# A change to a kernel

A Trainium2 kernel in raw Bass. Each change is traced through the code before it is run; then its result is given, and at the end why.

## The inputs

From the reference program:

~~~python
D_MODEL = 1024
BATCH = 1
SEQ = 128
DEPTH = 2
DEC_BATCH = 1
DEC_SEQ = 256
PAST_LEN = 128
GRID_W = 64
N_A_LAYERS = (DEPTH + 1) // 2
N_C_LAYERS = DEPTH // 2
MIX_W = D_MODEL
A_W = MIX_W // 2
HD_A = 64
H_A = A_W // HD_A
W_LORA = 64
A_LORA = 64
G_LORA = 128
A_COLS = 3 * A_W + 2 * W_LORA + 2 * A_LORA + G_LORA
B_W = MIX_W - A_W
H_B = 4
GD_B = B_W // H_B
CHUNK = 128
AB_COLS = A_COLS + 2 * B_W
CONV_W = 31
CONV_HALF = CONV_W // 2
N_KEYS = 128
N_EXPERTS = N_KEYS * N_KEYS
PEER_HEADS = 8
PEER_TOPK = 16
D_QUERY = 256
D_HALF = D_QUERY // 2
PEER_BLOCK = 128
EPS = 1e-6
LN_EPS = 1e-5
GN_EPS = 64e-5
kernel_name = 'hybrid_rwkv7_gmlp_conformer_peer_dit_step'
~~~

The reference program's inputs, by name, type and shape:

~~~text
x_prompt: float32 [1, 128, 1024]
x_sample: float32 [1, 256, 1024]
state_rwkv: float32 [1, 1, 2, 8, 64, 64]
c: float32 [1, 1024]
c_ctx: float32 [1024]
w_mod: float32 [2, 1024, 6144]
b_mod: float32 [2, 6144]
norm1: float32 [2, 1024]
norm2: float32 [2, 1024]
norm_f: float32 [1024]
w_in_ab: float32 [1, 1024, 2944]
mu_a: float32 [1, 1920]
w0: float32 [1, 2, 512]
w2: float32 [1, 2, 64, 512]
a0: float32 [1, 2, 512]
a2: float32 [1, 2, 64, 512]
g2: float32 [1, 128, 512]
k_k: float32 [1, 512]
k_a: float32 [1, 512]
r_k: float32 [1, 512]
lnx_g: float32 [1, 512]
lnx_b: float32 [1, 512]
lnv_g: float32 [1, 512]
lnv_b: float32 [1, 512]
w_s: float32 [1, 4, 128, 128]
b_s: float32 [1, 4, 128]
w_out_ab: float32 [1, 1024, 1024]
w_pw1: float32 [1, 1024, 2048]
b_pw1: float32 [1, 2048]
conv_k: float32 [1, 31, 1024]
conv_b: float32 [1, 1024]
lnc_g: float32 [1, 1024]
lnc_b: float32 [1, 1024]
w_pw2: float32 [1, 1024, 1024]
b_pw2: float32 [1, 1024]
w_query: float32 [2, 1024, 2048]
sub_keys: float32 [2, 2, 128, 128]
expert_u: float32 [2, 16384, 1024]
expert_v: float32 [2, 16384, 1024]
~~~

## The kernel

This version passes the check below. Parts that the changes do not touch are left out, as marked.

~~~python
from contextlib import ExitStack
import numpy as np
import concourse.bass as bass
from concourse import mybir
P = 128
D = 1024
DC = D // P
T_CTX, T_LAT = 128, 256
T = T_CTX + T_LAT
GROUPS = ((0, T_CTX), (T_CTX, T))
A_W = 512
HEAD = 64
NP_ = A_W // P
A_CH = 15
IN_CH = 23
CHUNK = 64
NCH = T // CHUNK
TS = T + 1
LAT0 = T_CTX + 1
CONV_W, HALO = 31, 15
# ... lines 21 to 29 stand in the diff
IN_SPLIT = 3
QT = 4
JQ = NK // QT
GRP = T // JQ
# ... lines 34 to 48 left out
SMALL = [
    ("ident", 128), ("mean_d", 128), ("iota", 128), ("zeros", 128), ("b_mod", 96), ("norm1", 16), ("norm2", 16),
    ("norm_f", 8), ("b_pw1", 16), ("conv_k", 8 * CONV_W), ("conv_b", 8), ("lnc_g", 8), ("lnc_b", 8), ("b_pw2", 8),
    ("sk", 2 * 2 * P), ("cvec", 16), ("sel", 4),
]
MIXER = [
    ("mean_p", 128), ("head_sum", 128), ("head_mean", 128), ("strict", 128), ("incl", 128), ("bands", 12 * 64),
    ("eye64", 64), ("keep", 2 * TS), ("pick", 128), ("mu", 15), ("w0", 8), ("a0", 8), ("k_k", 4), ("k_a", 4),
# ... lines 57 to 60 left out
def offsets(entries):
    at, out = 0, {}
    for name, n in entries:
        out[name] = (at, n)
        at += n
# ... lines 66 to 72 stand in the diff
    POS[_part] = _at
# ... lines 74 to 80 stand in the diff
START = [("q", j) for j in range(16)] + [("u", j) for j in range(JQ)]
N_START = len(START)
ROUTED = N_START - 3
PHASES = (
# ... lines 85 to 94 left out
        self.eng, self.sem, self.n = eng, sem, 0
# ... lines 96 to 136 left out
for _k, _d, _s in ((6, 0, 0), (7, 0, 2), (9, 1, 0)):
    for _q in range(4):
        MOD_STEP[RW_AT[(_d, "US"[_q % 2], _s + _q // 2)]] = (_k, _q)
for _k, _d, _s in ((6, 0, 2), (9, 1, 2)):
# ... lines 141 to 147 left out
def build_trunk(nc, x_t, small_d, mixer_d, w_tiles, e_u, e_v, y_t, s_new):
    ctx = ExitStack()
    with ctx:
        def sb(name, cols, dt=F32):
            return ctx.enter_context(nc.sbuf_tensor(name, [P, cols], dt))
        def sem(name):
            return ctx.enter_context(nc.semaphore(name))
        x_sb = sb("x_sb", DC * T)
        x3 = x_sb[:, :].rearrange("p (c t) -> p c t", t=T)
        ring = sb("ring", RING * D)
        small = sb("small", NSMALL)
        modv = sb("modv", 192)
        scale = sb("scale", 2 * 2 * 16)
        epsb = sb("epsb", 4)
        iota_h = sb("iota_h", P, F16)
        IN_AT = 20032
        MROW = D
        ARENA = 44096 - NMIXER - DC * T - 4
        with ExitStack() as mixers:
            h_sb = mixers.enter_context(nc.sbuf_tensor("h_sb", [P, DC * T + 4], F32))
            smallm = mixers.enter_context(nc.sbuf_tensor("smallm", [P, NMIXER], F32))
            arena = mixers.enter_context(nc.sbuf_tensor("arena", [P, ARENA], F32))
        with ExitStack() as parts:
            parts.enter_context(nc.sbuf_tensor("before_parts", [P, DC * T + 4 + NMIXER + IN_AT], F32))
            in_split = parts.enter_context(nc.sbuf_tensor("in_split", [P, IN_SPLIT * 2 * D], F32R))
            in_h = parts.enter_context(nc.sbuf_tensor("in_h", [P, 2 * DC * T], F32R))
        assert IN_AT + IN_SPLIT * 2 * D + 2 * DC * T <= ARENA - MROW
        in_hp = in_h[:, :].rearrange("p (x c t) -> p x c t", x=2, t=T)
        h3 = h_sb[:, 0:DC * T].rearrange("p (c t) -> p c t", t=T)
        split = sb("split", SPLIT * 2 * D, F32R)
# ... lines 178 to 190 left out
        bank = [halves[i // 4][:, i % 4 * 512:i % 4 * 512 + 512] for i in range(8)]
# ... lines 192 to 194 left out
        def sm(name, a=0, b=None):
            buf, at = (small, SM) if name in SM else (smallm, MX)
            o, n = at[name]
            return buf[:, o + a:o + (n if b is None else b)]
        def ar(o, n):
            assert o + n <= ARENA, (o, n)
            return arena[:, o:o + n]
# ... lines 202 to 207 stand in the diff
        tile_used = sem("split_tile_used")
        hi_ready = sem("tile_rounded")
        lo_ready = sem("tile_rest_ready")
        s_mixer = sem("mixer_consts_landed")
        row_ready = sem("mod_rows_evacuated")
# ... lines 213 to 230 left out
        mod_ready = sem("mod_scale_ready")
# ... lines 232 to 257 left out
        st_in = sem("stat_inputs")
        st_mm = sem("stat_products")
# ... lines 260 to 268 left out
        conv_act = sem("conv_activated")
        gm_norm = sem("gmlp_normed")
        out_used = sem("expert_out_added")
        res_done = sem("residual_added")
        ln_ready = sem("conv_inverse_root_ready")
        ln_spread = sem("conv_inverse_root_spread")
# ... lines 275 to 282 stand in the diff
        q_evac = sem("q_evacuated")
        s_mm = sem("scores_product")
        s_evac = sem("scores_evacuated")
        s_free = sem("scores_used")
# ... lines 287 to 298 left out
        sq3 = ar(0, 3072).rearrange("p (c t) -> p c t", t=T)
        root = ar(3072, T)
        rstd = ar(3072 + T, T)
        o = 0
        zs = ar(o, A_CH * TS).rearrange("p (c t) -> p c t", t=TS); o += A_CH * TS
        ZP = o
        zp = ar(o, A_CH * (TS + 2)).rearrange("p (c t) -> p c t", t=TS + 2)
        GM = ZP + A_CH * (TS + 2)
        gu = ar(GM, 4 * T).rearrange("p (c t) -> p c t", t=T)
        gv = ar(GM + 1536, 4 * T).rearrange("p (c t) -> p c t", t=T)
        gc = ar(GM + 3072, 4 * T).rearrange("p (c t) -> p c t", t=T)
        gs = ar(GM + 4608, 4 * T).rearrange("p (c t) -> p c t", t=T)
        gtok = ar(GM + 6144, 12 * P)
        yb = h_sb[:, 1540:1540 + 4 * T].rearrange("p (c t) -> p c t", t=T)
        kdsum = h_sb[:, 0:1540].rearrange("p (c t) -> p c t", t=TS)
        zshift = ar(GM + 7680, 2 * TS).rearrange("p (c t) -> p c t", t=TS)
        o = ZP
        def take(n):
            nonlocal o
            r = ar(o, n)
            o += n
            return r
        def c4(a):
            return a.rearrange("p (c t) -> p c t", t=TS)
# ... lines 323 to 327 left out
        xs_, us_ = ar(lt_o + 1536, 512), ar(lt_o + 1536 + 512, 512)
        tmp1, tmp2, tmp3 = (c4(ar(lt_o + i * 1540, 1540)) for i in range(3))
# ... lines 330 to 339 left out
        ya3 = ar(ZP + 1540, 4 * T)
        zc = ar(0, DC * NROW * ROWP).rearrange("p (c r t) -> p c r t", c=DC, t=ROWP)
        CO = DC * NROW * ROWP
        acc = ar(CO, DC * T).rearrange("p (c t) -> p c t", t=T)
        acq = ar(CO + 3072, DC * T).rearrange("p (c t) -> p c t", t=T)
        accs = ar(CO + 6144, DC * T).rearrange("p (c t) -> p c t", t=T)
        lroot = ar(CO + 9216 + T, T)
# ... lines 347 to 353 stand in the diff
        oh_i = hot_i[:, :].rearrange("p (s t i) -> p s t i", s=2, i=P)
        oh_j = hot_j[:, :].rearrange("p (t j) -> p t j", j=JQ)
        oh_g = hot_g[:, :].rearrange("p (t y j) -> p t y j", t=GRP, y=2)
        routeT = routes_t[:, :].rearrange("p (k t u) -> p k t u", t=T, u=2)
# ... lines 358 to 366 left out
        def take(n):
# ... lines 368 to 370 left out
            assert o <= 2 * QW
# ... lines 372 to 375 left out
        both = take(4096)
# ... lines 377 to 390 left out
        gsum = take(24).rearrange("p (b h k) -> p b h k", b=3, k=1)
        routes = take(3 * T).rearrange("p (k b x) -> p k b x", k=3, b=3)
        mrow = arena[:, ARENA - MROW:ARENA]
# ... lines 394 to 401 stand in the diff
            return bank[4 + g if g < 3 else 3]
        def norm_bufs(which):
            return ((sq3, h3, root, rstd), (psq, ph, proot, prstd), (fsq, ph, proot, prstd))[which]
        def row(a, m):
            return a[:, m, :].rearrange("p (r t) -> p r t", t=ROW)
        block = ctx.enter_context(nc.Block())
        @block.sync
        def _(sp):
            def put(n, src, free, count):
                if free is not None:
                    sp.wait_ge(free, count)
                sl = n % RING
                sp.dma_start(ring[:, sl * D:(sl + 1) * D], src).then_inc(w_land[sl], 16)
            def load(n, src):
                m = n - RING
                if m < 0:
                    put(n, src, None, 0)
                elif m < N_DENSE0:
                    put(n, src, dense_used, dense(m))
                elif m < POS["pw1"]:
                    put(n, src, lo_ready, m - N_DENSE0 + 1)
                elif m < POS["peer1"]:
                    put(n, src, dense_used, dense(m))
                else:
                    put(n, src, lo_ready, SEQ_TILES + m - POS["peer1"] + 1)
            def experts(l, wq):
                base = POS["peer%d" % l]
                E0 = SEQ_TILES * l
                for k, (kind, j) in enumerate(START):
                    load(base + k, w_tiles[wq + j] if kind == "q" else e_u[l, j])
                for first, uq, vq, _ in PHASES:
                    kinds = [(e_u, uq)] * (uq is not None) + [(e_v, vq)] * (vq is not None)
                    steps = 4 // len(kinds)
                    with sp.Fori(0, JQ // steps) as it:
                        for k in range(4):
                            src, q = kinds[k % len(kinds)]
                            j = val(it, steps, q * JQ + k // len(kinds))
                            put(base + first + k, src[l, bass.ds(j, 1), :, :].rearrange("o i d -> (o i) d"),
                                lo_ready, val(it, 4, E0 + first + k - RING + 1))
            sp.dma_start(small[:, :], small_d).then_inc(s_small, 16)
# ... lines 442 to 450 stand in the diff
                    sp.dma_start(smallm[:, half:], mixer_d[:, half:]).then_inc(s_mixer, 16)
            sp.wait_ge(rw_evV, RW_EV[RW_AT[(1, "S", 1)]][1])
            for d in range(2):
                sp.dma_start(s_new[d].rearrange("q p i -> p q i"), sm("s0", d * 256, (d + 1) * 256)
                             .rearrange("p (q i) -> p q i", i=HEAD)).then_inc(s_out, 16)
            experts(0, T_Q0)
            for n in range(POS["pw1"], POS["peer1"]):
                load(n, w_tiles[n - POS["pw1"] + T_PW1])
            experts(1, T_Q1)
            for c in range(0, DC, 2):
                sp.wait_ge(y_ready, c + 2)
                sp.dma_start(y_t.rearrange("(c p) t -> p c t", p=P)[:, c:c + 2], ph[:, c:c + 2]).then_inc(s_out, 16)
            sp.wait_ge(s_out, 16 * (2 + DC // 2))
        @block.gpsimd
        def _(pool):
            pool.memset(zp[:, :, 0:1], 0.0).then_inc(pool_init, 1)
            pool.memset(zp[:, :, T_CTX + 1:T_CTX + 2], 0.0).then_inc(pool_init, 1)
            pool.memset(zp[:, :, TS + 1:TS + 2], 0.0).then_inc(pool_init, 1)
            pool.memset(epsb[:, 0:1], EPS * (32.0 / D) ** 2).then_inc(pool_init, 1)
            pool.memset(epsb[:, 1:2], LN_EPS / 16).then_inc(pool_init, 1)
            pool.memset(epsb[:, 2:3], GN_EPS).then_inc(pool_init, 1)
            pool.memset(epsb[:, 3:4], LN_EPS * (32.0 / D) ** 2).then_inc(pool_init, 1)
            def rests(l):
                n0, e0 = POS["peer%d" % l], SEQ_TILES * l
                def rest(k, i=0):
                    r, p_ = (n0 + k) % RING, (e0 + k) % SPLIT
                    pool.wait_ge(hi_ready, val(i, 4, e0 + k + 1))
                    pool.tensor_tensor(split[:, (2 * p_ + 1) * D:(2 * p_ + 2) * D], ring[:, r * D:(r + 1) * D],
                                       split[:, 2 * p_ * D:(2 * p_ + 1) * D].bitcast(F32), ALU.subtract)\
# ... lines 480 to 487 left out
                with pool.Fori(0, POOL_TILES // 4 - 1) as it:
                    for k in range(4, 8):
                        rest(k, it)
            for m in range(IN_CH):
# ... lines 492 to 496 left out
                r, o = (POS["in"] + m) % RING * D, m % IN_SPLIT * 2 * D
                pool.wait_ge(in_hi, m + 1)
                pool.tensor_tensor(in_split[:, o + D:o + 2 * D], ring[:, r:r + D], in_split[:, o:o + D].bitcast(F32),
                                   ALU.subtract).then_inc(in_lo, 1)
# ... lines 501 to 525 stand in the diff
            def round_tile(l, e, it=None):
                n = POS["peer%d" % l] + e
                r, p_ = n % RING, (SEQ_TILES * l + e) % SPLIT
                i = 0 if it is None else it
                act.wait_ge(w_land[r], val(i, 16, 16 * (n // RING + 1)))
                act.wait_ge(tile_used, val(i, 4, SEQ_TILES * l + e + 1))
                act.activation(split[:, 2 * p_ * D:(2 * p_ + 1) * D], ring[:, r * D:(r + 1) * D], ACT.Copy)\
                   .then_inc(hi_ready, 1)
            def in_round(m):
                n = POS["in"] + m
                act.wait_ge(w_land[n % RING], 16 * (n // RING + 1))
                o = m % IN_SPLIT * 2 * D
                act.activation(in_split[:, o:o + D], ring[:, n % RING * D:(n % RING + 1) * D], ACT.Copy)\
                   .then_inc(in_hi, 1)
            def norm_act(l, which, ready=None, count=None):
                u = norm_n[0]
                norm_n[0] += 1
                sq3, h3, root = norm_bufs(which)[:3]
# ... lines 544 to 547 left out
                act.wait_ge(ss_ready, u + 1)
                act.activation(root[:, 0:TQ], bank[0][:, 0:TQ], ACT.Sqrt, bias=epsb[:, 0:1], scale=(32.0 / D) ** 2)\
                   .then_inc(rt_ready, 1)
                if (l, which) == (0, 0):
# ... lines 552 to 561 stand in the diff
                        for e in range(EARLY):
                            round_tile(l, e)
                    for c in range(DC):
                        act.wait_ge(xn_ready, DC * u + c + 1)
                        a, b = GROUPS[1]
                        act.activation(h3[:, c, a:b], sq3[:, c, a:b], ACT.Identity,
                                       scale=scale5[:, l, which, c, 1:2],
                                       bias=mod4[:, l, 24 * which + c, 1:2]).then_inc(h_ready, 1)
                        if (l, which) == (0, 0):
                            act.wait_ge(h_ready, c + 1)
                            act.activation(in_hp[:, 0, c], h3[:, c], ACT.Copy).then_inc(in_h_hi, 1)
                        if which == 1:
                            act.wait_ge(h_ready, DC * (2 * l + 1) + c + 1)
                            act.activation(hp4[:, 0, c], ph[:, c], ACT.Copy).then_inc(hi_h, 1)
# ... lines 576 to 581 left out
            for m in range(IN_CH):
                act.wait_ge(dense_used, dense(POS["in"] + m))
                if m + IN_SPLIT < IN_CH:
                    in_round(m + IN_SPLIT)
                ps = bank[m % 4]
                if m < A_CH:
                    st.mark(act.activation(zp[:, m, 1:1 + T_CTX], ps[:, 0:T_CTX], ACT.Copy))
                    act.activation(zp[:, m, 1 + LAT0:1 + TS], ps[:, T_CTX:T], ACT.Copy).then_inc(z_evac, 1)
                else:
                    dst = gu[:, m - 15, :] if m < 19 else gv[:, m - 19, :]
                    act.activation(dst, ps[:, 0:T], ACT.Copy).then_inc(z_evac, 1)
# ... lines 593 to 595 left out
            act.wait_ge(st_mm, 8)
            act.activation(gs[:, 0, :], bank[4][:, 0:T], ACT.Sqrt, bias=epsb[:, 1:2], scale=1.0 / 16).then_inc(st_rt, 1)
            for g in range(4):
                act.wait_ge(gm_t, g + 1)
                act.activation(gtok[:, g * T:(g + 1) * T], bank[g][:, 0:T], ACT.Copy).then_inc(gm_te, 1)
            mod_evac(2)
            act.wait_ge(zs_ready, A_CH)
# ... lines 603 to 607 left out
            mod_evac(3)
            act.wait_ge(kk_ss, 4)
            act.activation(tmp1[:, 0, :], bank[4][:, 0:TS], ACT.Sqrt).then_inc(kk_rt, 1)
            for d in range(2):
# ... lines 612 to 625 left out
                act.activation(rt_, tmp3, ACT.Exp, scale=-DECAY).then_inc(ex_ready, 1)
                act.activation(kt_, tmp3, ACT.Exp, scale=DECAY).then_inc(ex_ready, 1)
                act.wait_ge(lw_sum, 2 * d + 2)
                act.activation(at_, tmp1, ACT.Exp, scale=-DECAY).then_inc(ex_ready, 1)
                mod_evac((5, 8)[d])
                for j, (dd, name, g, e) in enumerate(RW_JOBS):
# ... lines 632 to 651 left out
                    if name in ("X", "U"):
                        w = 256 * len(SCAN[d][g])
                        act.activation(dst[:, 0:w], ps[:, 0:w], ACT.Copy).then_inc(rw_evA, 1)
                    else:
                        act.activation(dst, ps[:, :], ACT.Copy).then_inc(rw_evA, 1)
# ... lines 657 to 660 left out
            for p in range(4):
                act.wait_ge(st_mm, 12 + p + 1)
                act.activation(gmean[:, p, :], bank[4 + p][:, 0:TS], ACT.Sqrt, bias=epsb[:, 2:3]).then_inc(st_rt, 1)
            norm_act(0, 1, res_done, lambda c: c + 1)
            def peer_act(l):
# ... lines 666 to 668 left out
                for e, (kind, j) in enumerate(START):
                    act.wait_ge(tile_used, E0 + e + 1 + SPLIT)
                    if kind == "q":
                        if j >= 2:
                            act.wait_ge(s_mm, 16 * l + j - 1)
                        act.activation(q_sb[:, j % 2, :], bank[j % 2][:, 0:T], ACT.Copy).then_inc(q_evac, 1)
# ... lines 675 to 688 left out
                for first, uq, vq, gq_ in PHASES:
# ... lines 690 to 692 left out
                    def coef_hi(i, s):
                        v = val(i, steps, V0 + vq * JQ + s)
                        sl = s % 2
                        act.activation(cp4[:, sl, 0, :],
                                       buf4[:, vq % 2, bass.ds(val(i, steps, s), 1), :].rearrange("p o t -> p (o t)"),
                                       ACT.Copy).then_inc(chi, 1)
                    def body(i, last):
                        for s in range(steps):
                            e = first + w * s
                            if uq is not None:
# ... lines 703 to 705 left out
                                round_tile(l, e + SPLIT, it=i)
                                ub = 6 if vq is not None else (6, 5)[s % 2]
                                act.activation(buf4[:, uq % 2, bass.ds(val(i, steps, s), 1), :]
# ... lines 709 to 711 left out
                            if vq is not None:
                                if not (last and s == steps - 1):
                                    coef_hi(i, s + 1)
                                if not (last and vq == QT - 1):
                                    act.wait_ge(tile_used, val(i, 4, E0 + e + 1 + SPLIT))
                                    round_tile(l, e + SPLIT, it=i)
# ... lines 718 to 723 left out
                    with act.Fori(0, n - 1) as it:
                        body(it, False)
                    body(n - 1, True)
                for b in range(3):
                    for hf in range(2):
                        act.activation(otok[:, b, hf * 512:(hf + 1) * 512], bank[2 * b + hf][:, :], ACT.Copy)\
                           .then_inc(out_evac, 1)
            def scores(l, j):
# ... lines 732 to 734 left out
                act.activation(sc_sb[:, j % 2, :, :], bank[2 + j % 2][:, 0:T].rearrange("p (b k) -> p b k", k=P),
                               ACT.Copy).then_inc(s_evac, 1)
            peer_act(0)
            norm_act(1, 0, out_used, lambda c: 2 * c + 2)
            for m in range(8):
                act.wait_ge(dense_used, dense(POS["pw1"] + 2 * m + 1))
                act.activation(glug[:, m % 2, :], bank[2 * (m % 2) + 1][:, 0:T], ACT.Sigmoid,
                               bias=sm("b_pw1", 8 + m, 9 + m)).then_inc(glu_g, 1)
                act.wait_ge(glu_done, m + 1)
                act.activation(zc[:, m, 0, HALO + ROW:ROWP], zc[:, m, 1, HALO:2 * HALO], ACT.Copy)\
# ... lines 745 to 761 stand in the diff
            act.wait_ge(st_mm, 18)
            act.activation(lroot[:, 0:TQ], bank[5][:, 0:TQ], ACT.Sqrt, bias=epsb[:, 3:4], scale=(32.0 / D) ** 2)\
               .then_inc(st_rt, 1)
            for c in range(DC):
# ... lines 766 to 772 stand in the diff
                    act.wait_ge(res_done, DC + m - 1)
                act.activation(pw2t[:, m % 2, :], bank[m % 4][:, 0:T], ACT.Identity,
                               bias=sm("b_pw2", m, m + 1)).then_inc(pw2_ev, 1)
            norm_act(1, 1, res_done, lambda c: DC + c + 1)
            peer_act(1)
            norm_act(0, 2, out_used, lambda c: 16 + 2 * c + 2)
        @block.tensor
        def _(pe):
            norm_n = [0]
            def landed(n):
                pe.wait_ge(w_land[n % RING], 16 * (n // RING + 1))
            def wt(n, c):
                o = (n % RING) * D + c * P
                return ring[:, o:o + P]
            def norm_pe(which=0):
                sq3 = norm_bufs(which)[0]
                u = norm_n[0]
                norm_n[0] += 1
                for c in range(DC):
                    pe.wait_ge(sq_ready, DC * u + c + 1)
                    for g in range(4):
                        mm = pe.matmul(bank[0][32 * g:32 * g + 32, 0:TQ], sm("mean_d", 0, 32),
                                       sq3[:, c, TQ * g:TQ * g + TQ], start=(c == 0), stop=(c == DC - 1),
                                       skip_group_check=True)
                mm.then_inc(ss_ready, 1)
            def norm_spread(which=0):
                rstd = norm_bufs(which)[3]
# ... lines 800 to 805 left out
            def linear(n, out, rhs, ready=None, before=0):
                landed(n)
                for c in range(DC):
                    if ready is not None:
                        pe.wait_ge(ready, before + c + 1)
                    mm = pe.matmul(out, wt(n, c), rhs[c], start=(c == 0), stop=(c == DC - 1))
                mm.then_inc(dense_used, 1)
            hs = [h3[:, c, :] for c in range(DC)]
            pe.sem_inc(tok_mm, 2)
            pe.sem_inc(tile_used, SPLIT)
            pe.wait_ge(silc_ready, 1)
            def mod_step(k, q):
# ... lines 818 to 825 stand in the diff
                    landed(POS["mod%d" % k] + c)
                for c in (2 * q, 2 * q + 1):
                    n = POS["mod%d" % k] + c
                    for hf in range(2):
                        o = (n % RING) * D + hf * 512
                        g = 32 * (hf + 2 * (c % 2))
                        mm = pe.matmul(mod_bank(k)[g:g + 2, :], sil3[:, c, :], ring[:, o:o + 512],
                                       start=False, stop=True, skip_group_check=True)
                    mm.then_inc(dense_used, 1)
# ... lines 835 to 840 stand in the diff
                    pe.wait_ge(mod_added, k)
                for c in range(8):
                    o = MOD_COL + 2 * c
                    r, hf = (k % 2) * 512 + c % 4 * P, c // 4
                    mm = pe.matmul(bank[7][:, o:o + 2], mrow[:, r:r + P], sm("sel", 2 * hf, 2 * hf + 2),
# ... lines 846 to 855 stand in the diff
                    pe.wait_ge(z_evac, m - 3)
                pe.wait_ge(in_lo, m + 1)
                for c in range(DC):
                    if m == 0:
                        pe.wait_ge(in_h_lo, c + 1)
                    for x, y in PARTS:
                        o = (m % IN_SPLIT * 2 + x) * D + c * P
                        mm = pe.matmul(bank[m % 4][:, 0:T], in_split[:, o:o + P], in_hp[:, y, c, :],
                                       start=(c == 0 and x == 0 and y == 0), stop=(c == DC - 1 and x == 1))
                mm.then_inc(dense_used, 1)
            pe.wait_ge(z_evac, IN_CH)
            pe.wait_ge(s_mixer, 32)
            for g in range(4):
                pe.matmul(bank[g][:, 0:T], sm("mean_p"), gv[:, g, :], start=True, stop=True).then_inc(st_mm, 1)
            for g in range(4):
                pe.wait_ge(act_ready, g + 1)
                pe.matmul(bank[4][32 * g:32 * g + 32, 0:T], sm("mean_p", 0, 32), gs[:, g, :], start=True, stop=True,
                          skip_group_check=True).then_inc(st_mm, 1)
            pe.wait_ge(st_in, 4)
            mod_step(2, 0)
# ... lines 876 to 879 left out
            for g in range(4):
                pe.wait_ge(gm_norm, g + 1)
                for b in range(3):
                    mm = pe.transpose(bank[g][:, b * P:(b + 1) * P], gc[:, g, b * P:(b + 1) * P], sm("ident"))
                mm.then_inc(gm_t, 1)
                if g < 3:
                    mod_step(2, g + 1)
            for g in range(4):
                pe.wait_ge(gm_te, g + 1)
                pe.matmul(half_bank(g)[:, 0:T].rearrange("p (b t) -> p b t", t=P), sm("keep", 1, 2)[0:1].to_broadcast([1, P]),
                          sm("b_s", g * P, (g + 1) * P)[0:1].unsqueeze(1).to_broadcast([1, 3, P]), start=True,
                          stop=False, skip_group_check=True)
                for b in range(3):
                    mm = pe.matmul(half_bank(g)[:, b * P:(b + 1) * P], gtok[:, g * T + b * P:g * T + (b + 1) * P],
                                   sm("w_sT", g * P, (g + 1) * P), start=False, stop=True, skip_group_check=True)
                mm.then_inc(gm_mm, 1)
                if g == 1:
                    mod_turn(2)
                if g == 2:
                    mod_step(3, 0)
            for q in range(1, 4):
                mod_step(3, q)
            pe.wait_ge(act_ready, 7)
            pe.wait_ge(gm_ev, 4)
            for p in range(4):
                pe.matmul(bank[4][32 * p:32 * p + 32, 0:TS], sm("head_sum", 48, 80), tmp2[:, p, :], start=True,
                          stop=True, skip_group_check=True).then_inc(kk_ss, 1)
            mod_turn(3)
# ... lines 908 to 913 left out
            for d in range(2):
# ... lines 915 to 943 left out
                for j, (dd, name, g, e) in enumerate(RW_JOBS):
# ... lines 945 to 959 left out
                    if name in ("X", "U", "S", "Y"):
                        s = g
                        for ci, (chain, c) in enumerate(SCAN[d][s]):
                            which = 0 if chain == "lat" else 1
# ... lines 964 to 1040 left out
            for p in range(4):
                pe.matmul(bank[p][:, 0:TS], sm("head_mean"), ysum[:, p, :], start=True, stop=True).then_inc(st_mm, 1)
            pe.wait_ge(act_ready, 8)
            for p in range(4):
                pe.matmul(bank[4 + p][:, 0:TS], sm("head_mean"), gq[:, p, :], start=True, stop=True)\
                  .then_inc(st_mm, 1)
            pe.wait_ge(sc_ready, 3)
            for p in range(4):
                pe.matmul(bank[p][:, 0:TS], sm("head_sum"), tmp0[:, p, :], start=True, stop=True).then_inc(kk_ss, 1)
# ... lines 1050 to 1059 left out
            for m in range(RING):
# ... lines 1061 to 1065 left out
                mm.then_inc(dense_used, 1)
# ... lines 1067 to 1072 left out
            def peer_pe(l):
# ... lines 1074 to 1116 left out
                for first, uq, vq, gq_ in PHASES:
# ... lines 1118 to 1147 left out
                    def values(e, sl):
                        for b in range(3):
                            for hf in range(2):
                                for x, y in PARTS:
                                    mm = pe.matmul(bank[2 * b + hf][:, :], cp4[:, sl, x, b * P:(b + 1) * P],
                                                   part(e, y, hf * 512, (hf + 1) * 512), start=False, stop=True,
                                                   skip_group_check=True)
                        mm.then_inc(tile_used, 1)
                    def body(i):
                        for s in range(steps):
# ... lines 1158 to 1172 left out
                            elif gq_ is not None:
# ... lines 1174 to 1176 left out
                    with pe.Fori(0, JQ // steps) as it:
                        body(it)
                pe.wait_ge(out_evac, 6 * l + 6)
                for c in range(DC):
                    if c >= 2:
                        pe.wait_ge(out_used, 16 * l + 2 * c - 2)
                    for b in range(3):
                        mm = pe.transpose(bank[6 + c % 2][:, b * P:(b + 1) * P], otok[:, b, c * P:(c + 1) * P],
                                          sm("ident"))
                    mm.then_inc(out_t, 1)
            peer_pe(0)
            norm_pe()
            norm_spread()
# ... lines 1190 to 1195 stand in the diff
                    if m >= 2:
# ... lines 1197 to 1209 stand in the diff
                    mm = pe.matmul(bank[5][32 * g:32 * g + 32, 0:TQ], sm("mean_d", 0, 32),
                                   acq[:, c, TQ * g:TQ * g + TQ], start=(c == 0), stop=(c == DC - 1),
                                   skip_group_check=True)
            mm.then_inc(st_mm, 1)
            pe.wait_ge(ln_ready, 1)
            for g in range(4):
# ... lines 1216 to 1229 stand in the diff
            peer_pe(1)
            norm_pe(2)
            norm_spread(2)
        @block.vector
        def _(dve):
# ... lines 1235 to 1239 left out
            def bc(ap, shape):
                return ap.to_broadcast(shape)
            def norm_inverse(which):
                root, rstd = norm_bufs(which)[2:]
# ... lines 1244 to 1246 left out
            def norm_dve(l, which):
                sq3, h3 = norm_bufs(which)[:2]
                final = which == 2
                if (l, which) != (0, 0):
                    norm_inverse(which)
# ... lines 1252 to 1257 left out
                dve.wait_ge(mod_ready, 2 * l + which + 1)
                a, b = GROUPS[0]
                first = st.n
                for c in range(DC + 1):
                    if c < DC:
                        st.mark(dve.tensor_tensor(quarters(sq3[:, c, :]), quarters(x3[:, c, :]), spread, ALU.mult))
                    if c >= 1:
                        dve.wait_ge(v_step, first + c)
                        dve.tensor_scalar(h3[:, c - 1, a:b], sq3[:, c - 1, a:b], scale5[:, l, which, c - 1, 0:1],
                                          mod4[:, l, 24 * which + c - 1, 0:1], ALU.mult, ALU.add)\
                           .then_inc(xn_ready, 1)
            def mod_add(k):
                dve.wait_ge(row_mm, k + 1)
                o = MOD_COL
                dve.tensor_tensor(modv[:, 16 * k:16 * k + 16].rearrange("p (c g) -> p c g", g=2),
                                  bank[7][:, o:o + 16].rearrange("p (c g) -> p c g", g=2),
                                  sm("b_mod", 8 * k, 8 * k + 8).unsqueeze(2).to_broadcast([P, 8, 2]), ALU.add)\
                   .then_inc(mod_added, 1)
                dve.wait_ge(mod_added, k + 1)
                l, n = k // 6, k % 6 // 3
                if k % 3 == 1:
                    dve.scalar_tensor_tensor(
                        scale5[:, l, n], mod4[:, l, 24 * n + 8:24 * n + 16], 1.0,
                        sm("norm%d" % (n + 1), 8 * l, 8 * l + 8).unsqueeze(2).to_broadcast([P, 8, 2]),
                        ALU.add, ALU.mult).then_inc(mod_ready, 1)
# ... lines 1283 to 1296 left out
            for g in range(4):
                dve.wait_ge(st_mm, g + 1)
# ... lines 1299 to 1301 left out
            for g in range(4):
                dve.wait_ge(gm_spread, g + 1)
                st.link(dve.tensor_tensor(gc[:, g, :], gc[:, g, :], spread_bank(g)[:, 0:T], ALU.mult))
                dve.tensor_scalar(gc[:, g, :], gc[:, g, :], sm("lnv_g", g, g + 1), sm("lnv_b", g, g + 1),
                                  ALU.mult, ALU.add).then_inc(gm_norm, 1)
# ... lines 1307 to 1311 left out
            dve.wait_ge(zs_ready, A_CH)
# ... lines 1313 to 1324 left out
            for d in range(2):
# ... lines 1326 to 1366 left out
                for j, (dd, name, g, e) in enumerate(RW_JOBS):
# ... lines 1368 to 1386 left out
                    elif name == "D0":
                        dve.wait_ge(lt_ready, 18 * d + g + 1)
                        st.mark(dve.tensor_tensor(grp(dm), ps3, eye, ALU.add))
                        dve.tensor_tensor(grp(dT), grp(em), eye, ALU.add).then_inc(rw_evV, 1)
                        dve.wait_ge(rw_evV, RW_EV[j][1])
                        dve.tensor_tensor(grp(em), grp(ltm), band(1), ALU.mult).then_inc(lt_ready, 1)
                    elif name[:2] == "GT":
                        lev = LEVELS.index(int(name[2:]))
                        dve.tensor_tensor(grp(dT), grp(dT), ps3, ALU.add).then_inc(rw_evV, 1)
                        if lev + 1 < len(LEVELS):
                            dve.tensor_tensor(grp(em), grp(ltm), band(lev + 2), ALU.mult).then_inc(lt_ready, 1)
                    elif name == "S":
                        s = g
                        n = len(SCAN[d][s])
                        for ci, (chain, c) in enumerate(SCAN[d][s]):
                            which = 0 if chain == "lat" else 1
# ... lines 1403 to 1436 left out
            for p in range(4):
                dve.wait_ge(st_mm, 8 + p + 1)
# ... lines 1439 to 1441 left out
            for p in range(4):
                dve.wait_ge(kk_ss, 4 + p + 1)
                dve.tensor_tensor(rt_[:, p, :], zs[:, 8 + p, :], bank[p][:, 0:TS], ALU.mult).then_inc(bonus_read, 1)
# ... lines 1445 to 1465 left out
            for m in range(8):
                dve.wait_ge(dense_used, dense(POS["out"] + m))
# ... lines 1468 to 1489 left out
            def peer_dve(l):
# ... lines 1491 to 1544 left out
                for first, uq, vq, gq_ in PHASES:
# ... lines 1546 to 1582 left out
                    def gate_half(i, s, h):
# ... lines 1584 to 1590 left out
                        dst = buf4[:, gq_ % 2, :, bass.ds(val(i, steps * GRP, s * GRP + h * GRP // 2), GRP // 2)]
                        dve.tensor_reduce(total, cols, AX, ALU.add).then_inc(sum_ready, 1)
# ... lines 1593 to 1595 left out
                    def body(i, last):
                        for s in range(steps):
# ... lines 1598 to 1611 left out
                            if gq_ is not None:
                                gb = 7 if (vq is not None) else (7, 4)[s % 2]
                                dve.wait_ge(tok_mm, val(i, steps, M0 + gq_ * JQ + s + 3))
                                dst = buf4[:, gq_ % 2, :, bass.ds(val(i, steps * GRP, s * GRP), GRP)]
# ... lines 1616 to 1630 left out
                    with dve.Fori(0, n - 1) as it:
                        body(it, False)
# ... lines 1633 to 1640 left out
            def conv(m, i, t):
                out = row((acc, accs)[t % 2], m)
                dve.wait_ge(conv_tap, val(i, TAP_ROUND, m * DVE_TAPS + t - 1))
                dve.scalar_tensor_tensor(out, zc[:, m, :, bass.ds(val(i, TAP_ROUND, t), ROW)],
# ... lines 1645 to 1654 stand in the diff
                    zc[:, m, :, HALO:HALO + ROW], bank[2 * (m % 2)][:, 0:T].rearrange("p (r t) -> p r t", t=ROW),
                    sm("b_pw1", m, m + 1), glug[:, m % 2, :].rearrange("p (r t) -> p r t", t=ROW),
                    ALU.add, ALU.mult).then_inc(glu_done, 1)
                if m >= 2:
                    conv_join(m - 2)
                dve.wait_ge(halo_done, 2 * m + 2)
                dve.tensor_scalar(row(acc, m), zc[:, m, :, 0:ROW], sm("conv_k", m, m + 1), sm("conv_b", m, m + 1),
                                  ALU.mult, ALU.add).then_inc(conv_tap, 1)
# ... lines 1663 to 1683 stand in the diff
                residual(1, 16, m, pw2t[:, m % 2, :], None).then_inc(res_done, 1)
            dve.wait_ge(res_done, 16)
            norm_dve(1, 1)
            peer_dve(1)
            dve.wait_ge(out_used, 32)
            norm_dve(0, 2)
def _constants():
    c = {}
    c["ident"] = np.eye(P)
    c["mean_d"] = np.full((P, P), 1.0 / D)
# ... lines 1694 to 1709 left out
    keep = np.ones((2, TS))
# ... lines 1711 to 1722 left out
def _tiles(w):
    n = w.shape[1] // P
    return w.reshape(DC, P, n, P).transpose(2, 1, 0, 3).reshape(n, P, D)
def kernel(**inputs):
# ... lines 1727 to 1729 left out
    sm = _constants()
# ... lines 1731 to 1739 left out
        sm[k] = _cols(a[k][0])
# ... lines 1741 to 1754 left out
    small, mixer = (np.ascontiguousarray(cc([sm[k] for k, _ in part], 1)) for part in (SMALL, MIXER))
    pw1 = _tiles(a["w_pw1"][0])
    pw1 = pw1.reshape(2, 8, P, D).transpose(1, 0, 2, 3).reshape(16, P, D)
    mod = [a["w_mod"][l].reshape(DC, P, 6, D).transpose(2, 0, 1, 3).reshape(48, P, D) for l in range(2)]
# ... lines 1759 to 1775 left out
~~~

## The check

Each version is built for the chip and then run in the instruction-level simulator with its race detector on. The run must end, and the outputs must be finite and agree with the reference within bounds. A version can fail by a data race, a semaphore race, a deadlock, NaN or inf, wrong values, a read of memory that it has not written, or a refusal by the build. The simulator fills memory that was never written with NaN and refuses most reads of bytes that still belong to an earlier tile.

## Change 1, to the kernel above

~~~diff
--- before.py
+++ after.py
@@ -21,9 +21,9 @@
 ROW = 64
 NROW = T // ROW
 ROWP = ROW + 2 * HALO
-DVE_TAPS = 19
-POOL_TAPS = CONV_W - DVE_TAPS
-TAP_STEP, TAP_ROUND = 4, 4
+DVE_TAPS = 24
+PE_TAPS = CONV_W - DVE_TAPS
+TAP_ROUND = 4
 NK = 128
 RING = 4
 SPLIT = 4
@@ -66,7 +66,8 @@
     return out, at
 SM, NSMALL = offsets(SMALL)
 MX, NMIXER = offsets(MIXER)
-STREAM = [("mod0", DC), ("mod1", DC), ("in", IN_CH)] + [("mod%d" % _k, DC) for _k in range(2, 10)] + [
+HEAD_T = 2 * DC
+STREAM = [("in", IN_CH)] + [("mod%d" % _k, DC) for _k in range(2, 10)] + [
     ("out", 8), ("peer0", SEQ_TILES), ("pw1", 16), ("mod10", DC), ("mod11", DC), ("pw2", 8), ("peer1", SEQ_TILES)]
 POS, _at = {}, 0
 for _part, _n in STREAM:
@@ -74,7 +75,7 @@
     _at += _n
 N_DENSE0 = POS["peer0"]
 N_DENSE = POS["peer1"] - SEQ_TILES
-T_Q0, T_PW1, T_Q1 = N_DENSE0, N_DENSE0 + 16, N_DENSE + 16
+T_Q0, T_PW1, T_Q1 = HEAD_T + N_DENSE0, HEAD_T + N_DENSE0 + 16, HEAD_T + N_DENSE + 16
 EARLY = 2
 def dense(n):
     return n + 1 - (SEQ_TILES if n >= POS["pw1"] else 0)
@@ -202,6 +203,8 @@
         mod4 = modv[:, :].rearrange("p (l c g) -> p l c g", l=2, g=2)
         scale5 = scale[:, :].rearrange("p (l n c g) -> p l n c g", l=2, n=2, g=2)
         s_x = sem("x_landed")
+        head_land = [sem("head_tiles_landed%d" % i) for i in range(HEAD_T // 2)]
+        head_rows = sem("head_mod_rows")
         s_small = sem("small_landed")
         w_land = [sem("w_landed%d" % i) for i in range(RING)]
         dense_used = sem("dense_tile_used")
@@ -275,8 +278,8 @@
         glu_g = sem("glu_gate_ready")
         glu_done = sem("glu_done")
         conv_tap = sem("conv_taps_added")
-        prod_ready = sem("conv_products_ready")
-        pool_tap = sem("conv_products_added")
+        diag_ready = sem("conv_diagonals_ready")
+        tap_mm = sem("conv_tap_products")
         conv_done = sem("conv_chunks_done")
         halo_done = sem("halo_done")
         pw2_ev = sem("pw2_evacuated")
@@ -347,7 +350,7 @@
         lrstd = ar(CO + 9216 + 2 * T, T)
         glug = ar(CO + 9216 + 3 * T, 2 * T).rearrange("p (c t) -> p c t", t=T)
         pw2t = ar(CO + 9216 + 5 * T, 2 * T).rearrange("p (c t) -> p c t", t=T)
-        prod = ar(CO + 9216 + 7 * T, 2 * POOL_TAPS * T).rearrange("p (s w t) -> p s w t", s=2, t=T)
+        diag = ar(CO + 9216 + 7 * T, DC * PE_TAPS * P).rearrange("p (m w c) -> p m w c", m=DC, c=P)
         buf4 = gated[:, :].rearrange("p (w j t) -> p w j t", w=2, t=T)
         def pairs(ap):
             return ap.rearrange("p t (c u) -> p t c u", u=2)
@@ -394,8 +397,17 @@
         silc = sm("cvec")
         sil3 = silc.rearrange("p (c g) -> p c g", g=2)
         nil = sm("zeros").bitcast(BF16)
+        def head_tile(i):
+            if i < 4:
+                return smallm[:, i * D:(i + 1) * D]
+            if i < 7:
+                return h_sb[:, (i - 4) * D:(i - 3) * D]
+            if i == 7:
+                return ar(3072 + 2 * T, D)
+            return ar(ZP + A_CH * (TS + 2) + (i - 8) * D, D)
+        assert ZP + A_CH * (TS + 2) + DC * D <= IN_AT
         def mod_bank(k):
-            return bank[2 + k if k < 2 else 7 if k < 10 else 6]
+            return bank[2 + k if k < 2 else 7 if k < 10 else (5, 2)[k - 10]]
         def half_bank(p):
             return bank[4 + p if p < 3 else 0]
         def spread_bank(g):
@@ -442,9 +454,11 @@
             xd = x_t.rearrange("(c p) t -> p c t", p=P)
             for c in (0, 4):
                 sp.dma_start(x3[:, c:c + 4], xd[:, c:c + 4]).then_inc(s_x, 16)
+            for i in range(HEAD_T):
+                sp.dma_start(head_tile(i), w_tiles[i]).then_inc(head_land[i // 2], 16)
             half = NMIXER // 2
             for n in range(N_DENSE0):
-                load(n, w_tiles[n])
+                load(n, w_tiles[HEAD_T + n])
                 if n == POS["in"] + 4:
                     sp.dma_start(smallm[:, 0:half], mixer_d[:, 0:half]).then_inc(s_mixer, 16)
                 if n == POS["in"] + 6:
@@ -501,25 +515,16 @@
             rests(0)
             pool.wait_ge(h_ready, 24)
             pool.memset(zc[:, :, :, :], 0.0).then_inc(pool_init, 1)
-            for m in range(DC):
-                pool.wait_ge(prod_ready, POOL_TAPS * (m + 1))
-                pr = prod[:, m % 2]
-                q = POOL_TAPS // 4
-                pool.tensor_tensor(pr[:, 0:2 * q], pr[:, 0:2 * q], pr[:, 2 * q:4 * q], ALU.add).then_inc(pool_tap, 1)
-                pool.wait_ge(pool_tap, 4 * m + 1)
-                pool.tensor_tensor(pr[:, 0:q], pr[:, 0:q], pr[:, q:2 * q], ALU.add).then_inc(pool_tap, 1)
-                pool.wait_ge(pool_tap, 4 * m + 2)
-                pool.tensor_tensor(pr[:, 0], pr[:, 0], pr[:, 1], ALU.add).then_inc(pool_tap, 1)
-                pool.wait_ge(pool_tap, 4 * m + 3)
-                pool.tensor_tensor(acq[:, m, :], pr[:, 0], pr[:, 2], ALU.add).then_inc(pool_tap, 1)
             rests(1)
         @block.scalar
         def _(act):
             st = Steps(act, a_step)
             norm_n = [0]
             def mod_evac(k):
-                act.wait_ge(dense_used, dense(POS["mod%d" % k] + 7))
-                if k >= 2:
+                if k < 2:
+                    act.wait_ge(head_rows, k + 1)
+                else:
+                    act.wait_ge(dense_used, dense(POS["mod%d" % k] + 7))
                     act.wait_ge(row_mm, k - 1)
                 act.activation(mrow[:, (k % 2) * 512:(k % 2 + 1) * 512], mod_bank(k)[:, :], ACT.Copy)\
                    .then_inc(row_ready, 1)
@@ -552,10 +557,10 @@
                     mod_evac(0)
                     mod_evac(1)
                 if which < 2:
-                    act.wait_ge(mod_ready, 2 * l + which + 1)
                     if (l, which) == (0, 0):
                         for m in range(IN_SPLIT):
                             in_round(m)
+                    act.wait_ge(mod_ready, 2 * l + which + 1)
                     if which == 1 and l == 0:
                         act.wait_ge(s_out, 32)
                     if which == 1:
@@ -745,17 +750,12 @@
                    .then_inc(halo_done, 1)
                 act.activation(zc[:, m, 1, 0:HALO], zc[:, m, 0, ROW:HALO + ROW], ACT.Copy).then_inc(halo_done, 1)
                 act.wait_ge(halo_done, 2 * m + 2)
-                if m >= 2:
-                    act.wait_ge(pool_tap, 4 * m - 4)
-                with act.Fori(0, POOL_TAPS // TAP_STEP) as it:
-                    for t in range(TAP_STEP):
-                        w = DVE_TAPS + t
-                        act.activation(prod[:, m % 2, bass.ds(it * TAP_STEP + t, 1), :].rearrange(
-                                           "p o (r t) -> p (o r) t", t=ROW),
-                                       zc[:, m, :, bass.ds(it * TAP_STEP + w, ROW)], ACT.Copy,
-                                       scale=small[:, bass.ds(it * (DC * TAP_STEP) + (SM["conv_k"][0] + DC * w + m),
-                                                              1)]).then_inc(prod_ready, 1)
+                for w in range(PE_TAPS):
+                    k = DC * (DVE_TAPS + w) + m
+                    act.activation(diag[:, m, w, :], sm("ident"), ACT.Copy, scale=sm("conv_k", k, k + 1))\
+                       .then_inc(diag_ready, 1)
             mod_evac(10)
+            mod_evac(11)
             for c in range(DC):
                 act.wait_ge(st_in, 6 + c)
                 act.activation(acq[:, c, :], accs[:, c, :], ACT.Square).then_inc(act_ready, 1)
@@ -766,7 +766,6 @@
                 act.wait_ge(st_in, 14 + c)
                 act.activation(h3[:, c, :], accs[:, c, :], ACT.Silu, scale=sm("lnc_g", c, c + 1),
                                bias=sm("lnc_b", c, c + 1)).then_inc(conv_act, 1)
-            mod_evac(11)
             for m in range(8):
                 act.wait_ge(dense_used, dense(POS["pw2"] + m))
                 if m >= 2:
@@ -818,8 +817,8 @@
                 if q == 0:
                     if 2 <= k < 10:
                         pe.wait_ge(mod_added, k)
-                    elif k >= 10:
-                        pe.wait_ge(row_ready, k)
+                    elif k == 11:
+                        pe.wait_ge(glu_done, 8)
                     pe.matmul(mod_bank(k)[:, :], nil[:, 0:P], nil.unsqueeze(1).to_broadcast([P, 2, 2 * P]),
                               start=True, stop=True)
                 for c in (2 * q, 2 * q + 1):
@@ -835,6 +834,18 @@
             def mod_rows(k):
                 for q in range(4):
                     mod_step(k, q)
+            def head_mod_rows(k):
+                pe.matmul(mod_bank(k)[:, :], nil[:, 0:P], nil.unsqueeze(1).to_broadcast([P, 2, 2 * P]),
+                          start=True, stop=True)
+                for c in range(DC):
+                    if c % 2 == 0:
+                        pe.wait_ge(head_land[(DC * k + c) // 2], 32)
+                    for hf in range(2):
+                        g = 32 * (hf + 2 * (c % 2))
+                        mm = pe.matmul(mod_bank(k)[g:g + 2, :], sil3[:, c, :],
+                                       head_tile(DC * k + c)[:, hf * 512:(hf + 1) * 512],
+                                       start=False, stop=True, skip_group_check=True)
+                mm.then_inc(head_rows, 1)
             def mod_turn(k):
                 pe.wait_ge(row_ready, k + 1)
                 if k >= 1:
@@ -846,10 +857,10 @@
                                    start=True, stop=True)
                 mm.then_inc(row_mm, 1)
             norm_pe()
-            mod_rows(0)
-            mod_rows(1)
+            head_mod_rows(0)
             norm_spread()
             mod_turn(0)
+            head_mod_rows(1)
             mod_turn(1)
             for m in range(IN_CH):
                 if m >= 4:
@@ -1190,6 +1201,16 @@
             def mean(c):
                 pe.wait_ge(conv_done, c + 1)
                 return pe.matmul(bank[4][:, 0:T], sm("mean_d"), acc[:, c, :], start=(c == 0), stop=(c == DC - 1))
+            def taps(m):
+                pe.wait_ge(halo_done, 2 * m + 2)
+                pe.wait_ge(diag_ready, PE_TAPS * (m + 1))
+                if m >= 2:
+                    pe.wait_ge(conv_done, m - 1)
+                for w in range(PE_TAPS):
+                    t = DVE_TAPS + w
+                    mm = pe.matmul(bank[6 + m % 2][:, 0:T].rearrange("p (r t) -> p r t", t=ROW), diag[:, m, w, :],
+                                   zc[:, m, :, t:t + ROW], start=(w == 0), stop=(w == PE_TAPS - 1))
+                mm.then_inc(tap_mm, 1)
             pe.wait_ge(out_used, 16)
             for m in range(8):
                 for w in range(2):
@@ -1197,13 +1218,24 @@
                         pe.wait_ge(glu_done, m - 1)
                     linear(POS["pw1"] + 2 * m + w, bank[2 * (m % 2) + w][:, 0:T], hs,
                            h_ready if m == w == 0 else None, 2 * DC)
+                if m == 7:
+                    mod_step(10, 0)
+                    mod_step(10, 1)
+                if m >= 1:
+                    taps(m - 1)
                 if m >= 3:
                     mean(m - 3)
-            pe.wait_ge(glu_done, 7)
-            mod_rows(10)
-            for c in range(DC - 3, DC):
-                mm = mean(c)
-            mm.then_inc(st_mm, 1)
+            mod_step(10, 2)
+            mod_step(10, 3)
+            taps(DC - 1)
+            mod_step(11, 0)
+            mod_step(11, 1)
+            mean(5)
+            mod_step(11, 2)
+            mean(6)
+            mod_step(11, 3)
+            mean(7).then_inc(st_mm, 1)
+            mod_turn(10)
             for c in range(DC):
                 pe.wait_ge(act_ready, 9 + c)
                 for g in range(4):
@@ -1216,14 +1248,11 @@
                 mm = pe.matmul(bank[g][:, 0:TQ], sm("mean_d")[32 * g:32 * g + 32],
                                lrstd[32 * g:32 * g + 32, 0:TQ], start=True, stop=True)
             mm.then_inc(ln_spread, 1)
-            mod_turn(10)
-            mod_rows(11)
-            pe.wait_ge(conv_act, 8)
             mod_turn(11)
             for m in range(8):
                 if m >= 4:
                     pe.wait_ge(pw2_ev, m - 3)
-                linear(POS["pw2"] + m, bank[m % 4][:, 0:T], hs)
+                linear(POS["pw2"] + m, bank[m % 4][:, 0:T], hs, conv_act if m == 0 else None)
             norm_pe(1)
             norm_spread(1)
             pe.wait_ge(res_done, 16)
@@ -1645,10 +1674,11 @@
                                          small[:, bass.ds(val(i, DC * TAP_ROUND, SM["conv_k"][0] + DC * t + m), 1)],
                                          out, ALU.mult, ALU.add).then_inc(conv_tap, 1)
             def conv_join(m):
-                dve.wait_ge(pool_tap, 4 * (m + 1))
+                dve.wait_ge(tap_mm, m + 1)
                 dve.wait_ge(conv_tap, DVE_TAPS * (m + 1))
                 st.link(dve.tensor_tensor(acc[:, m, :], acc[:, m, :], accs[:, m, :], ALU.add))
-                dve.tensor_tensor(acc[:, m, :], acc[:, m, :], acq[:, m, :], ALU.add).then_inc(conv_done, 1)
+                dve.tensor_tensor(acc[:, m, :], acc[:, m, :], bank[6 + m % 2][:, 0:T], ALU.add)\
+                   .then_inc(conv_done, 1)
             for m in range(DC):
                 dve.wait_ge(glu_g, m + 1)
                 dve.scalar_tensor_tensor(
@@ -1663,21 +1693,22 @@
                 dve.tensor_scalar(row(accs, m), zc[:, m, :, 1:1 + ROW], sm("conv_k", DC + m, DC + m + 1), None,
                                   ALU.mult).then_inc(conv_tap, 1)
                 conv(m, 0, 2)
-                with dve.Fori(0, (DVE_TAPS - 3) // TAP_ROUND) as it:
+                conv(m, 0, 3)
+                with dve.Fori(0, (DVE_TAPS - 4) // TAP_ROUND) as it:
                     for t in range(TAP_ROUND):
-                        conv(m, it, 3 + t)
+                        conv(m, it, 4 + t)
             conv_join(DC - 2)
             conv_join(DC - 1)
             dve.wait_ge(st_mm, 17)
             for c in range(DC):
                 dve.tensor_tensor(accs[:, c, :], acc[:, c, :], bank[4][:, 0:T], ALU.subtract).then_inc(st_in, 1)
+            mod_add(10)
             dve.wait_ge(st_in, 13)
             dve.wait_ge(st_rt, 6)
             dve.reciprocal(lrstd[:, 0:TQ], lroot[:, 0:TQ]).then_inc(ln_ready, 1)
             dve.wait_ge(ln_spread, 1)
             for c in range(DC):
                 dve.tensor_tensor(quarters(accs[:, c, :]), quarters(accs[:, c, :]), spread_ln, ALU.mult).then_inc(st_in, 1)
-            mod_add(10)
             mod_add(11)
             for m in range(8):
                 dve.wait_ge(pw2_ev, m + 1)
~~~

### Trace

1. Hunks in order.
- Constants: `DVE_TAPS` 19→24, `PE_TAPS` = 7, `TAP_STEP` gone.
- `STREAM` loses mod0 and mod1; `HEAD_T` = 16 shifts the `w_tiles` indices.
- New semaphores: `head_land[8]`, `head_rows`, `diag_ready`, `tap_mm`. `prod_ready` and `pool_tap` are removed.
- `diag` replaces `prod` in the arena.
- `head_tile` places 16 tiles in `smallm`, `h_sb` and `arena`. `mod_bank(10)` becomes bank 5 and `mod_bank(11)` bank 2.
- SP loads the head tiles, then the ring with shifted indices.
- Pool loses its tap additions.
- ACT: `mod_evac` waits on `head_rows` for k<2, `in_round` moves before the `mod_ready` wait, diagonals replace products, and `mod_evac(11)` moves up.
- PE: `mod_step` waits, `head_mod_rows`, reordered head, `taps`, reordered tail, and pw2's `linear` now takes `conv_act`.
- DVE: `conv_join` reads banks 6/7, an extra `conv(m, 0, 3)`, and `mod_add(10)` moves up.

2. Head tiles. Do they overlap live bytes? Tiles 4–6 fill `h_sb` 0..3072 of 3076. Tile 7 sits at arena 3840..4864, just past sq3, root and rstd, which end at 3840. ZP = 15·385 = 5775 and GM = 5775 + 15·387 = 11580, so tiles 8–15 fill 11580..19772, below `IN_AT` 20032. That clears the moved `in_round` writes into `in_split`, and the Pool memsets of `zp` lie below 11580. Tiles 0–3 need NMIXER ≥ 4096; part of that table is left out.

3. Who overwrites them? `h3` is written after `mod_ready` 1, which comes from `mod_add(1)` behind `row_mm` 2. PE issues `mod_turn(1)` after both `head_mod_rows`. The first mixer DMA into `smallm` follows `load(4)`, whose put waits `dense_used` ≥ dense(0) = 1. That increment is on the first in-projection group, later than every head matmul, and the Trainium skill's tensor engine page says MATMULs complete in program order. gu and zs writes follow in-projection too.

4. Head semaphores. Each `head_land[i]` gets two DMAs, and the wait is for the full 32, so partial counts cannot satisfy it. `head_rows` rises once per k; ACT waits 1 then 2. PE does rows(0), `norm_spread`, `mod_turn(0)`, rows(1), `mod_turn(1)`. ACT's `mod_evac(1)` waits only on rows(1), which needs nothing from ACT beyond `row_ready` 1. No cycle.

5. `diag`. CO = 8·6·94 = 4512; start 4512+9216+2688 = 16416; length 8·7·128 = 7168; end 23584. The old `prod` ended at 25632, so the region shrinks. Each (m, w) has its own slot, so no reuse wait is needed. The largest conv_k index is 8·30+7 = 247 of 248. A diagonal of the identity scaled per partition gives conv_k[c]·zc[c], the right product, in fp32 from SBUF into PSUM, 384 columns.

6. DVE taps. Taps 0, 1, 2, 3, then (24−4)/4 = 5 rounds of four: 4..23. For m=0, t=4 the wait is `conv_tap` ≥ 3, meaning taps 0..2 have finished, the last even one included. For the last, t=23, it is ≥ 22, which covers tap 21. PE supplies taps 24..30. All 31 are covered.

7. `taps` banks. taps(m) writes bank 6+m%2. First trip: taps(0) runs at PE m=1, with waits halo_done 2 and diag_ready 7; `out_used` 16 has retired the peer transposes in banks 6/7. Middle: taps(4) waits conv_done 3, that is conv_join(2), the previous reader of bank 6. Last: taps(7) waits conv_done 6, join(5), the previous reader of bank 7. join(5) runs in DVE trip 7 and needs tap_mm 6, issued at PE m=6. No cycle. `mean(7)` waits conv_done 8 before `mod_turn(10)` writes bank 7, so join(7) has read it.

8. Removed Pool block. `acq` is now written only by ACT's Square. Pool goes on to `rests(1)`, gated by `hi_ready` of peer1 tiles, which ACT raises much later. Nothing uses `pool_tap` now.

9. mod10 and mod11. Bank 5 is zeroed at PE m=7, with peer0's outputs evacuated. The variance group in bank 5 follows `mod_turn(10)`, which waits `row_ready` 11, so ACT has read it. Bank 2 was read by DVE in glu(7), and `mod_step(11,0)` waits `glu_done` 8. The `ln_spread` matmul into bank 2 waits `ln_ready`, behind `st_rt` 6 from ACT, issued after `mod_evac(11)` on a queue the skill calls strict FIFO. The `mrow` halves differ (k%2), and `row_mm` ≥ 9 and ≥ 10 retire the previous readers. DVE's moved `mod_add(10)` needs `row_mm` 11, which PE issues without needing a later DVE result.

10. The tail after the LayerNorm spread. PE writes `bank[g][:, 0:TQ]` for g = 0..3 and raises `ln_spread`. DVE then runs eight multiplies `accs[:, c, :] * spread_ln`, each raising `st_in`, and each needs all four quarters, hence banks 0..3. The definition line of `spread_ln` is left out, but these matmuls are what it waits for. ACT turns each `st_in` 14+c into one Silu, raising `conv_act`.

11. What holds PE back from those banks now? The removed line was `pe.wait_ge(conv_act, 8)`, which covered all eight multiplies. The replacement is `linear(POS["pw2"] + m, bank[m % 4][:, 0:T], hs, conv_act if m == 0 else None)`. With `before=0`, the c=0 matmul waits only `conv_act` ≥ 1, then writes `bank[0][:, 0:384]` with `start=True`. At that count DVE has finished only multiply c=0; c=1..7 still read bank 0 columns 0:TQ.

12. Could `mod_turn(11)` close it? It waits `row_ready` 12 (ACT, before the Squares) and `mod_added` 11, from `mod_add(10)`, which now sits before the spread multiplies on DVE. Neither says anything about the eight multiplies. The weight landing wait does not either. The m=1..3 writes to banks 1..3 come after `conv_act` 8 through m=0's last chunk, so only bank 0 is exposed.

13. Is the exposure real in time? After multiply 0, ACT does one Silu and PE can start while DVE has up to seven multiplies left. The skill's PSUM page says a TensorE write against a VectorE read of one bank × quadrant collides, and a later multiply would also read pw2 partial sums as inverse deviations. No semaphore orders this pair.

14. Weighing. Head placement (tiles 0–3 apart, step 2), taps, diagonals and the moved mod steps close on printed lines. The fault is bank 0 in the first pw2 group, written with seven reads of the spread not ordered before it. It is unordered on every schedule, so the race detector should meet it before any value comparison. Forecast: a data race on PSUM bank 0 between pw2's first matmul and the LayerNorm multiplies.

Verdict before the run: it fails with a data race (chance of passing: 6 in 100).

### Result

The version failed with a data race.

~~~text
PsumBankConflict: PSUM bank conflict (core 0): PE WRITE(banks0) and the earlier DVE READ(banks0) both use PSUM bank 0, partitions 0-31, and nothing orders them: the earlier instruction is DVE instruction #2192 and engine PE is only synchronized with DVE instructions through #2185.
Prior Instruction I-16100 : DVE TensorTensor out=[dt.float32@arena_set+13344:[[35519, 128], [1, 384]]] in=[dt.float32@arena_set+13344:[[35519, 128], [1, 384]], dt.float32@banks0_set:[[2048, 128], [512, 4], [1, 96]]] op=AluOpType.mult  update:S[stat_inputs]++1
Current Instruction I-10716 :  PE Matmult wait:S[conv_activated]>=1 out=[dt.float32@banks0_set:[[2048, 128], [1, 384]]] in=[dt.float32@h_sb_set:[[3076, 128], [1, 384]], dt.float32@ring_set+3072:[[4096, 128], [1, 128]]] start_tensor_calc=True stop_tensor_calc=False tile_size=(128, 128) tile_position=(0, 0) 
~~~

## Trying a fix

Steps 11 and 14 found this fault: PE's write waits `conv_activated` >= 1 into `banks0` partitions 0-31, while DVE #2192 still reads the spread there and PE is synchronized only through #2185. A repair must order all eight multiplies first; `st_in` at 21 does that.

~~~diff
--- before.py
+++ after.py
@@ -1250,4 +1250,5 @@
             mm.then_inc(ln_spread, 1)
             mod_turn(11)
+            pe.wait_ge(st_in, 21)
             for m in range(8):
                 if m >= 4:
~~~

The subtractions bring `st_in` to 13 and the eight multiplies to 21, all on DVE, so the new wait orders every spread read before bank 0 is written. The `conv_act` waits per chunk stay and still guard `h3`. No multiply needs a PE result after `ln_spread`, so no cycle arises. The remaining risk is a second fault in the later tail, or a semaphore count shaped by left-out lines; both look small. Chance of passing: 90 in 100.

The patched version passed the check.

The run confirms that `pe.wait_ge(st_in, 21)` orders all eight multiplies before the first pw2 write, and that this version builds and ends without a race or deadlock; it was not run on a chip. The patch cures the fault. It gives up the overlap of pw2's first matmuls with the multiplies, though not with the remaining Silus. Ordering the multiplies first is not the only possible repair, as "must" suggests: another place to mend is the bank of the m = 0 product, in PE's write and ACT's read together.

## Why change 1 failed

The deciding rule is the message's ordering rule: accesses by two engines to the same partitions of one PSUM bank must be ordered. Here the eight DVE reads need the spread values, so PE's write must come after them, and a count that the first multiply suffices to raise orders only that one. Before the change, `pe.wait_ge(conv_act, 8)` protected these lines.

The Trainium skill's PSUM page says a TensorE write against a VectorE read of one bank and quadrant raises an error and mostly gives wrong read data, so on a chip the results would be harmed when they overlap (not run).

The trace in hindsight. The forecast was right, and steps 10 and 11 decided it. Step 11 says DVE "has finished only multiply c=0"; `conv_act` ≥ 1 shows at least c = 0. The output offset 13344 is the `accs` base 10656 plus 7·384, so the read in the message is the last multiply, c = 7. Step 10 rested on the left-out `spread_ln` definition, and the message confirms the four-bank read. Step 2 left open whether NMIXER reaches 4096; the printed arena row of 35519 gives 44096 − 3076 − 35519 = 5501, so tiles 0–3 fit. The patched version's pass agrees with the remaining steps on which the verdict relied.

To carry over. When a wait for a full count is replaced by per-chunk waits on a matmul's input, check what else the full count retired, here the last readers of the PSUM bank that the first matmul overwrites.
